# A change to a kernel

A Trainium2 kernel in raw Bass. Each change is traced through the code before it is run; then its result is given, and at the end why.

## The inputs

From the reference program:

~~~python
D_MODEL = 1024
BATCH = 1
SEQ = 256
DEPTH = 2
N_MIXERS = 2
N_A = (DEPTH + 1) // 2
N_B = DEPTH // 2
SSM_EXPAND = 2
D_INNER = SSM_EXPAND * D_MODEL
SSM_HEAD_DIM = 64
SSM_HEADS = D_INNER // SSM_HEAD_DIM
SSM_GROUPS = 8
SSM_HPG = SSM_HEADS // SSM_GROUPS
SSM_STATE = 128
CONV_K = 4
CONV_DIM = D_INNER + 2 * SSM_GROUPS * SSM_STATE
SSM_IN_DIM = D_INNER + CONV_DIM + SSM_HEADS
NORM_GROUP = D_INNER // SSM_GROUPS
CHUNK = 128
DT_MIN = 0.001
DT_MAX = 0.1
MLA_HEADS = 16
Q_LORA = 384
KV_LORA = 256
QK_NOPE = 64
QK_ROPE = 32
V_DIM = 64
QK_DIM = QK_NOPE + QK_ROPE
MLA_IN_DIM = Q_LORA + KV_LORA + QK_ROPE
ROPE_THETA = 10000.0
Q_BLOCK = 128
D_FF = 2816
EPS = 1e-6
N_A_LAYERS = DEPTH // 2
N_B_LAYERS = DEPTH - N_A_LAYERS
CONV_WIDTH = 3
N_HEADS = 8
HEAD_DIM = 64
ATT_WIDTH = N_HEADS * HEAD_DIM
RMS_EPS = 1e-6
_drawn_inputs = setup_inputs
def setup_inputs(seed=0):
    out = dict(first_inputs(seed))
    for name, value in second_inputs(seed + 1).items():
        if name != "x":
            out[name + "_2"] = value
    return out
def setup_inputs(seed=0):
    import zlib
    import numpy as np
    out = dict(_drawn_inputs(seed))
    spreads = {}
    factors = {'mla_q_a_norm': 7.234,
     'mla_kv_a_norm': 4.603,
     'mla_q_norm': 7.662,
     'mla_k_norm': 7.533,
     'norm_a_2': 3.686,
     'norm_kv_2': 8.0,
     'norm_b_2': 8.0,
     'norm_f_2': 2.858}
    for name, (base, spread) in spreads.items():
        noise = np.random.default_rng([zlib.crc32(name.encode()), seed]).standard_normal(out[name].shape)
        drawn = base * np.exp(spread * noise) if base else spread * noise
        out[name] = __import__('jax').numpy.asarray(drawn.astype(out[name].dtype))
    for name, factor in factors.items():
        out[name] = (out[name] * factor).astype(out[name].dtype)
    return out
~~~

## The kernel

This version passes the check below. Parts that the changes do not touch are left out, as marked.

~~~python
from contextlib import ExitStack
import numpy as np
import concourse.bass as bass
from concourse import mybir
P = 128
T = 256
TB = T // P
D = 1024
KD = D // P
FF = 2816
KF = FF // P
CW = 256
# ... lines 13 to 22 left out
QK = NOPE + ROPE
# ... lines 24 to 44 left out
PAIRED = (2, 4, 6, 8)
# ... lines 46 to 54 left out
def down_unit_at(order, n):
    at = order.index(n)
    return at + sum(m in PAIRED for m in order[:at])
# ... lines 58 to 71 left out
def weight_norm(u):
    def first(name):
        return sum(len(UNITS_OF[before.rstrip("0123")]) for before in PHASES[:PHASES.index(name)])
    n = u - first("stick")
    if 0 <= n < 8:
        return [(512 * k, 512 * k + 512, (NORM_KV, NORM_B)[n // 4] + 4 * (n % 2) + k) for k in range(4)]
    n = u - first("mamba") - 25
# ... lines 79 to 83 left out
MAMBA_TURNS = {"dt": 1, "acs": 1, "btok": 1, "xs": 1, "cb": 1, "y": 1, "decay": 0, "state": 0, "g": TB}
# ... lines 85 to 116 left out
def mamba_slots(n):
    found = []
    if n == 0:
        found.append(("dt", 0))
    if n == 8:
        found.append(("acs", 0))
    if n in (4, 6):
        found.append(("btok", (n - 4) // 2))
    if n in (12, 14, 16, 18):
        found.append(("xs", (n - 12) // 2))
    if n >= 21:
        found.append(("g", n - 21))
    if 12 <= n < 14 + G:
        found.append(("cb", n - 12))
    for name, first in (("y", 13), ("decay", 12), ("state", 13)):
        if 0 <= n - first < G:
            found.append((name, n - first))
    return found
# ... lines 135 to 147 left out
def program(nc, t, out):
# ... lines 149 to 153 left out
    with ctx:
        def sem(name):
            return ctx.enter_context(nc.semaphore(name))
        def sb(name, shape, dt=F32):
            return ctx.enter_context(nc.sbuf_tensor(name, shape, dt))
        def overlaid(*specs):
            with ExitStack() as inner:
                return [inner.enter_context(nc.sbuf_tensor(*s)) for s in specs]
# ... lines 162 to 166 left out
        xT_hi, xT_lo = overlaid(("xT_hi", [P, KD, T], F32R), ("xT_lo", [P, KD, T], F32R))
        _, t1, _, t2 = overlaid(("_x1", [P, 5 * T], F32), ("t1", [P, 512], F32), ("_x2", [P, 6 * T], F32),
# ... lines 169 to 183 left out
        newton, rot = overlaid(("newton", [P, 2, MH], F32), ("rot", [P, 4, HALF], F32))
# ... lines 185 to 197 left out
        hT_hi, hT_lo = overlaid(("hT_hi", [P, KF, T], F32R), ("hT_lo", [P, KF, T], F32R))
        BT, CT, Btok, conv, E, xdt, xdtd, state, dtT = overlaid(
# ... lines 200 to 202 left out
        k_tok, qT, kT = overlaid(("k_tok", [P, TB, MH, QK], F32), ("qT", [P, MH, T], F32),
                                 ("kT", [P, MH, T], F32))
        (o_tok,) = overlaid(("o_tok", [P, TB, MH * VD], F32))
        (squares,) = overlaid(("squares", [P, TB, MH, QK], F32))
        zr1, _, zn0, zr0, _, zn1 = overlaid(
# ... lines 208 to 212 left out
        sg, h, junk, xn = overlaid(("sg", [P, TB, CW], F32), ("h", [P, TB, CW], F32),
                                   ("junk", [P, D], F32), ("xn", [P, TB, D], F32))
        (sz, _, ys, xsT, off, dtv, dta, dte, dt, ea, dA, nacs, eacs, dend, gss, gms, grs, sz0) = overlaid(
# ... lines 216 to 221 left out
        (kv_tok, q_tok, proj, lss, lms, lrs, kr, rope_a, rope_b, qss, qrs, kss, krs, nbias, pinv, kcol) = overlaid(
# ... lines 223 to 228 left out
        (_, pm, _, pT) = overlaid(
            ("_kv", [P, TB, MH, NOPE + VD + 1], F32), ("pm", [P, 3, 512], F32),
            ("_q1", [P, MH, QK], F32), ("pT", [P, 2, 512], F32))
        (c_sb, g_sb, v_sb, y_sb, _, ct, ft) = overlaid(
            ("c_sb", [P, T], F32), ("g_sb", [P, T], F32), ("v_sb", [P, T], F32), ("y_sb", [P, T], F32),
            ("_xn2", [P, D + TB * D], F32), ("ct", [P, TB, 512], F32), ("ft", [P, 4, T], F32))
        (s_kT, _, s_v, s_qT, s_g, og) = overlaid(
            ("s_kT", [P, 4, T], F32), ("_xn", [P, D + TB * D], F32), ("s_v", [P, TB, AW], F32),
            ("s_qT", [P, 4, T], F32), ("s_g", [P, 4, T], F32), ("og", [P, 2, T], F32))
        (f_gain,) = overlaid(("f_gain", [P, D], F32))
# ... lines 239 to 245 stand in the diff
            ("causal", [P, P], F32), ("strict", [P, P], F32))
        sb("region_g", [P, 9024])
        def psum(name, n):
            return ctx.enter_context(nc.psum_tensor(name, [P, n, 512], F32))
        acc = psum("acc", 4)
        tr = psum("tr", 2)
        aux = psum("aux", 2)
# ... lines 253 to 255 left out
        raw_landed = [sem(f"raw_landed{i}") for i in range(RING)]
        hi_ready = sem("hi_ready")
        lo_ready = sem("lo_ready")
        unit_used = sem("unit_used")
        half_done = sem("half_done")
        t_made = sem("t_made")
# ... lines 262 to 267 stand in the diff
        acc_read = [sem(f"acc_read{i}") for i in range(4)]
        turned = sem("turned")
        turn_hi = sem("turn_hi")
        tr_read = [sem(f"tr_read{i}") for i in range(2)]
        x_landed = [[sem(f"x_landed{b}{half}") for half in range(2)] for b in range(TB)]
        norms_landed = sem("norms_landed")
# ... lines 274 to 286 left out
        dve_chain = sem("dve_chain")
# ... lines 288 to 354 left out
        def acc_free(inst, p, b, n=1):
            inst.then_inc(acc_read[2 * (p % 2) + b], n)
        def turn_done(eng, k, more=0):
            eng.wait_ge(tr_read[k % 2], k // 2 + 1 + more)
        def turn_free(inst, k):
            inst.then_inc(tr_read[k % 2], 1)
        def col(n):
            return cols[:, n // P, n % P:n % P + 1]
        def z_banks(pl, odd):
            return (acc[:, 2 * (pl % 2):2 * (pl % 2) + 2, :] if odd else tr), aux[:, odd, :]
# ... lines 365 to 401 left out
        def _(sp):
# ... lines 403 to 406 left out
            def load(u, pieces, lap=None):
                if lap is not None:
# ... lines 409 to 508 left out
        def _(pe):
# ... lines 510 to 516 left out
            def claim_turn(k, more=0):
                if k >= 2:
                    turn_done(pe, k - 2, more)
# ... lines 520 to 525 left out
            def input_turn(name, tb, half):
                src = x if unscaled(name) else xn
                if src is xn:
# ... lines 529 to 540 left out
            def first_step(unit_part):
                k = c.turn - 2
                for half in range(2):
                    turn_done(pe, k + half)
# ... lines 545 to 547 left out
                for half in range(2):
                    turn_done(pe, k + 2 + half)
                    unit_part(half, 1)
            def scaled_step(quarter, between=lambda: None):
                k = c.turn - 2
                turn_done(pe, k)
                quarter(0, 0)
                quarter(1, 0)
                turn_done(pe, k + 1)
# ... lines 557 to 561 left out
                turn_done(pe, k + 2)
                quarter(0, 1)
                quarter(1, 1)
                turn_done(pe, k + 3)
                quarter(2, 1)
                quarter(3, 1)
            def token_unit(u, p, k0, nk, kt, width, lap=0, tbs=(0, 1), source=(xT_hi, xT_lo), at=0, done=True, mark=None,
                           stride=None, first=0):
                if first:
                    pe.wait_ge(first_lo, first)
# ... lines 572 to 659 left out
            def ffn(f):
# ... lines 661 to 665 left out
                if u0 == 0:
                    k = c.turn - 2
                    def piece(u, part, tb):
                        token_unit(u, p0, 4 * u + 2 * part, 2, KD, 512, tbs=(tb,), done=part == 1 and tb == 1,
                                   at=FIRST * part, first=0 if part else u + 1)
                    turn_done(pe, k)
                    piece(0, 0, 0)
                    turn_done(pe, k + 1)
# ... lines 674 to 678 left out
                    turn_done(pe, k + 2)
                    piece(1, 0, 0)
                    turn_done(pe, k + 3)
# ... lines 682 to 706 left out
                def seven(n, u, p):
                    first, last = n == PAIRED[0], n == PAIRED[-1]
# ... lines 709 to 719 left out
                    turn_done(pe, k0 + n)
                    pe.wait_ge(s_lo_ready, f * (NC // 2) + n // 2 + 1)
                    if first and f == 0:
                        pe.wait_ge(cols_ready, len(row_tiles))
                    elif first:
                        pe.wait_ge(parts_read, f)
                    product(aux[:, 0, :], *rows(0, 0), *block(u, 0), first, last)
# ... lines 727 to 729 left out
                    product(aux[:, 1, :], *row_sum(2), *block(u + 1, 2), first, last)
                    if first:
                        claim_turn(kq)
                    inst = product(tr[:, kq % 2, :], *row_sum(1), *block(u + 1, 0), first, last)
                    if last:
                        inst.then_inc(turned, 1)
                    if first:
                        claim_turn(kp)
                    inst = product(tr[:, kp % 2, :], *row_sum(0), *block(u + 1, 1), first, last)
# ... lines 739 to 741 left out
                sum_units((hT_hi, hT_lo), KF, lambda n: turn_done(pe, k0 + n),
                          middle=lambda: h_turn(k0 + NC - 1), order=down_order(c.next), paired=seven)
            def mamba():
                pe.wait_ge(consts, 9)
                pe.wait_ge(masks_ready, 1)
                def gate_part(quarter, tb):
                    half, second = quarter // 2, quarter % 2
                    token_unit(c.unit + half, c.pair, 2 * quarter, 2, KD, 512, tbs=(tb,), at=FIRST * second,
                               done=tb == 1 and second == 1)
# ... lines 751 to 770 left out
                def small(n, only=None):
                    for name, g in mamba_slots(n):
# ... lines 773 to 800 left out
                        elif name == "xs":
# ... lines 802 to 806 left out
                            for j in range(4):
                                last = pe.transpose(aux[:, 1, j * P:(j + 1) * P], xsT[:, j, P:T], ident[:])
# ... lines 809 to 823 left out
                        elif name == "y":
                            claim_turn(k)
                            pe.wait_ge(xdt_ready, g + 1)
                            turn_done(pe, cb_turn[g])
# ... lines 828 to 834 left out
                        elif name == "state":
# ... lines 836 to 838 left out
                            pe.matmul(aux[:, 0, 0:GW], Btok[:, g, :], xdtd[:], start=True, stop=True)\
# ... lines 840 to 863 left out
                def gated_ready(n):
                    if n in (1, 2, 4):
                        small(22 + (1, 2, 4).index(n))
                    for tb in range(TB):
                        turn_done(pe, g_turn[n // 2] + tb)
                sum_units((hT_hi, hT_lo), DI // P, gated_ready)
            def mla():
# ... lines 871 to 873 left out
                def block(u, s, tb, k0, nk, first, last, width, source, at=0, stride=None):
                    pe.wait_ge(lo_ready, u + 1)
                    p, b = mla_bank(s)
                    if first:
# ... lines 878 to 880 left out
                    for kk in range(nk):
                        w = slice(kk * stride + at, kk * stride + at + width)
                        inst = product(bank(p0 + p, b)[:, 0:width], source[0][:, k0 + kk, ts], source[1][:, k0 + kk, ts],
                                       w_hi[:, u % RING, w], w_lo[:, u % RING, w],
                                       first and kk == 0, last and kk == nk - 1)
                    return inst
                both = (xT_hi, xT_lo)
                def proj_turn(tb, j):
                    acc_done(pe, p0 + mla_bank(2 * tb + j)[0], j)
                    first, n = ((0, 3), (3, 2))[j]
                    turn([(m * P, proj[:, tb, (first + m) * P:(first + m + 1) * P]) for m in range(n)],
# ... lines 892 to 900 left out
                turn_done(pe, k_in)
# ... lines 902 to 905 left out
                turn_done(pe, k_in + 1)
# ... lines 907 to 910 left out
                turn_done(pe, k_in + 2)
# ... lines 912 to 917 left out
                turn_done(pe, k_in + 3)
# ... lines 919 to 924 left out
                for tb in range(TB):
                    for j in range(2):
                        turn_done(pe, k0 + MLA_TURNS["p", tb, j])
# ... lines 928 to 941 left out
                def scores(r):
# ... lines 943 to 946 left out
                    turn_done(pe, k0 + MLA_TURNS["q", tb, h0 // 4])
                    for kb in range(tb + 1):
                        turn_done(pe, k0 + MLA_TURNS["k", kb, h0 // 4])
# ... lines 950 to 960 left out
                def values(r):
                    tb, h0, nh = mla_round(r)
                    turn_done(pe, k0 + MLA_TURNS["t", r])
                    if r >= 2:
                        pe.wait_ge(o_read, r - 1)
                    for j in range(nh):
                        for kb in range(tb + 1):
                            at = (j * (tb + 1) + kb) * P
                            last = pe.matmul(aux[:, r % 2, j * (VD + 1):(j + 1) * (VD + 1)], pT[:, r % 2, at:at + P],
# ... lines 970 to 976 left out
                def out_part(n, tb, kk):
                    u, p = u0 + 8 + n, p0 + SUM_PAIR[tb]
                    pe.wait_ge(lo_ready, u + 1)
                    turn_done(pe, k0 + MLA_TURNS["o", 4 * tb + n])
# ... lines 981 to 1191 left out
            def turn_rows(n, count):
                pe.transpose(aux[:, n == 0, n % 4 * P:n % 4 * P + count], rows[0:count, n, :],
                             ident[0:count, 0:count]).then_inc(cols_turned, 1)
            def keep_busy(n):
                for _ in range(n):
                    pe.matmul(aux[:, 0, 0:P], ident[:], ident[:], start=True, stop=True)
# ... lines 1198 to 1211 left out
        def _(act):
# ... lines 1213 to 1218 left out
            def split(u, lap=None):
# ... lines 1220 to 1223 left out
                elif lap is None:
# ... lines 1225 to 1231 left out
                if norm is None:
                    inst = act.activation(w_hi[:, u % RING, 0:n], raw[:, u % RING, 0:n], ACT.Copy)
                else:
                    for a, b, n in norm:
                        inst = act.activation(w_hi[:, u % RING, a:b], raw[:, u % RING, a:b], ACT.Copy, scale=col(n))
# ... lines 1237 to 1241 left out
            def high(dst, at, k, scale, last):
                inst = act.activation(dst, tr[:, k % 2, at:at + P], ACT.Copy, scale=scale)
                if last:
                    inst.then_inc(turn_hi, 1)
            def split_first(u, part):
# ... lines 1247 to 1251 left out
                for half in range(n):
                    at = slice(part * FIRST + half * FIRST // n, part * FIRST + (half + 1) * FIRST // n)
                    act.activation(w_hi[:, u, at], raw[:, u, at], ACT.Copy).then_inc(hi_ready if part else first_hi, 1)
# ... lines 1255 to 1268 left out
            def input_high(tb):
                for half in range(2):
                    act.wait_ge(turned, c.turn + 1)
                    if not unscaled(c.name):
                        act.activation(xT_hi[:, 4 * half:4 * half + 4, tb * P:(tb + 1) * P],
                                       heads(tr[:, c.turn % 2, :], 4), ACT.Copy).then_inc(turn_hi, 1)
# ... lines 1275 to 1317 left out
            def sums(units, parts=None):
                c.unit += units
                c.pair += 2
                if parts:
                    split_to(c.unit)
                    parts()
                split_to(c.unit + (1 if c.next in SCALED else 2))
            def ffn(f):
# ... lines 1326 to 1330 left out
                def gate(n, lap=0):
                    act.wait_ge(unit_used, lap * 4 + (u0 + 2 * n + 2))
                    for tb in range(TB):
                        act.activation(sg[:, tb, :], bank(p0 + n, tb)[:, 0:CW], ACT.Silu,
                                       scale=rstd[:, tb:tb + 1]).then_inc(gated, 1)
                def hidden_high(n, at, lap=0):
                    k = k0 + n
                    act.wait_ge(turned, lap * 2 + (k + 1))
                    act.activation(hT_hi[:, bass.ds(at, 2), :].rearrange("p f t -> p (f t)"), tr[:, k % 2, :],
                                   ACT.Copy).then_inc(turn_hi, 1)
                def row_copy(i):
                    act.wait_ge(turned, i * 2 + (k0 + 1))
                    act.activation(s_sum[:, bass.ds(i, 1), 2 * P:].rearrange("p a (b t) -> p (a b) t", b=2),
                                   heads(tr[:, k0 % 2, :], 4)[:, 1:4:2, :], ACT.Copy)
                def row_sums_high(i):
                    act.wait_ge(s_made, i + (f * (NC // 2) + 1))
                    act.activation(s_hi[:, bass.ds(i, 1), :].rearrange("p f t -> p (f t)"),
                                   s_sum[:, bass.ds(i, 1), :].rearrange("p f t -> p (f t)"), ACT.Copy)\
# ... lines 1349 to 1355 stand in the diff
                        for v in range(2):
                            split(u0 + 4 + 2 * j + v, 4 * i)
                        if j == 0:
                            row_copy(i)
                        hidden_high(j, i * 4 + 2 * j, i)
                        if j == 0:
# ... lines 1362 to 1372 left out
            def mamba():
# ... lines 1374 to 1378 left out
                for tb in range(TB):
# ... lines 1380 to 1383 left out
                    acc_free(act.activation(dtT[0:NH, tb * P:(tb + 1) * P], bank(c.pair + 1, tb)[0:NH, 0:P],
                                            ACT.Copy), c.pair + 1, tb)
# ... lines 1386 to 1389 left out
                def time_steps():
# ... lines 1391 to 1393 left out
                    link(act.activation(dte[:], dta[:], ACT.Exp, scale=-1.0))
# ... lines 1395 to 1400 left out
                def small(n):
                    slots = []
                    for name, g in mamba_slots(n):
                        slots.append((name, g, c.turn))
                        c.turn += MAMBA_TURNS[name]
                    for name, g, k in sorted(slots, key=lambda slot: slot[0] != "decay"):
                        if name == "acs":
                            act.wait_ge(turned, k + 1)
                            act.activation(eacs[:], tr[:, k % 2, NH:2 * NH], ACT.Exp)
                            act.activation(dend[:], tr[:, k % 2, (TB + 1) * P:(TB + 1) * P + NH], ACT.Exp, scale=-1.0)
                            sums = tr[:, k % 2, 0:TB * NH].rearrange("p (b n) -> p b n", b=TB)
                            act.activation(nacs[:], sums, ACT.Copy, scale=-1.0)
                            turn_free(act.activation(dtT[0:NH, :], tr[0:NH, k % 2, P:P + T], ACT.Copy), k)
                            turn_done(act, k)
                            act.dma_start(decay_rows[:, :], dtT[0:NH, :]).then_inc(sums_stored, 16)
                        elif name == "btok":
                            act.wait_ge(turned, k + 1)
                            turn_free(act.activation(Btok[:, 4 * g:4 * g + 4, :].rearrange("p g n -> p (g n)"),
                                                     tr[:, k % 2, :], ACT.Copy), k)
                        elif name == "xs":
                            act.wait_ge(turned, k + 1)
                            turn_free(act.activation(ys[:, 0, 512 * g:512 * (g + 1)], tr[:, k % 2, :], ACT.Copy), k)
                            act.wait_ge(xs_made, g + 1)
                            act.activation(ys[:, 1, 512 * g:512 * (g + 1)], aux[:, 1, :], ACT.Copy).then_inc(xs_read, 1)
# ... lines 1425 to 1435 left out
                        elif name == "state":
                            act.wait_ge(state_made, g + 1)
                            act.activation(state[:], aux[:, 0, 0:GW], ACT.Copy).then_inc(state_read, 1)
# ... lines 1439 to 1441 left out
                        elif name == "g":
                            for tb in range(TB):
                                act.wait_ge(turned, k + tb + 1)
                                act.activation(hT_hi[:, 4 * g:4 * g + 4, tb * P:(tb + 1) * P],
                                               heads(tr[:, (k + tb) % 2, :], 4), ACT.Copy).then_inc(turn_hi, 1)
                def first_tap(s):
                    act.wait_ge(unit_used, u0 + 2 * s + 2)
                    p = p0 + s
                    if s < 8:
                        if s:
                            act.wait_ge(conv_done, s)
                        for ft in range(4):
                            tile = conv_tile(s) + ft
                            act.activation(conv[:, ft, :], bank(p, ft // 2)[:, ft % 2 * T:(ft % 2 + 1) * T],
                                           ACT.Identity, scale=col(P + 3 * 32 + tile),
# ... lines 1457 to 1513 left out
            def mla():
# ... lines 1515 to 1519 left out
                def read_proj(tb, part):
# ... lines 1521 to 1528 left out
                    acc_free(act.activation(proj[:, tb, at:at + width], bank(p0 + p, b)[:, 0:width], ACT.Copy,
                                            scale=rstd[:, tb:tb + 1]), p0 + p, b)
# ... lines 1531 to 1544 left out
                def read_q(tb, n):
# ... lines 1546 to 1551 left out
                    acc_free(act.activation(q_tok[:, tb].rearrange("p h d -> p (h d)")[:, 512 * n:512 * (n + 1)],
                                            bank(p0 + p, b), ACT.Copy, scale=lrs[:, tb, 0:1]), p0 + p, b)
# ... lines 1554 to 1558 left out
                def read_kv(tb, m):
# ... lines 1560 to 1565 left out
                    acc_free(act.activation(kv_tok[:, tb, 4 * m:4 * m + 4, 0:NOPE + VD], heads(bank(p0 + p, b), 4),
                                            ACT.Copy, scale=lrs[:, tb, 1:2]), p0 + p, b)
# ... lines 1568 to 1580 left out
                def read_turn(kind, tb, quad):
# ... lines 1582 to 1584 left out
                    if kind == "q":
                        inst = act.activation(qT[0:QK, 4 * quad:4 * quad + 4, tb * P:(tb + 1) * P], src, ACT.Copy)
                    else:
                        inst = act.activation(kT[0:QK, 4 * quad:4 * quad + 4, tb * P:(tb + 1) * P], src, ACT.Copy,
                                              scale=kcol[0:QK, :])
                    turn_free(inst, k)
# ... lines 1591 to 1601 left out
                def read_weights(r):
# ... lines 1603 to 1606 left out
                    turn_free(act.activation(pT[:, r % 2, :], tr[:, k % 2, :], ACT.Copy), k)
                def out_high(n):
# ... lines 1609 to 1611 left out
                    act.activation(xT_hi[:, 2 * m:2 * m + 2, tb * P:(tb + 1) * P], heads(tr[:, k % 2, 0:2 * P], 2),
                                   ACT.Copy).then_inc(turn_hi, 1)
# ... lines 1614 to 1691 left out
            def short_conv():
                layer_input()
                for tb in range(TB):
# ... lines 1695 to 1698 left out
                    acc_free(act.activation(ct[:, tb, :], bank(c.pair, tb), ACT.Copy), c.pair, tb)
                    split_to(c.unit + 4)
                for f in range(KD + 1):
                    if f == 1:
                        k = c.turn
                        act.wait_ge(turned, k + 1)
                        turn_free(act.activation(ft[:, :, 0:P], heads(tr[:, k % 2, :], 4), ACT.Copy), k)
                        turn_done(act, k)
                        turn_done(act, k + 1)
                        c.turn += 2
                        act.activation(g_sb[:], ft[:, 3, :], ACT.Silu).then_inc(gate_ready, 1)
                    elif f:
# ... lines 1711 to 1713 left out
                        act.activation(c_sb[:], bank(p, 0)[:, T:2 * T], ACT.Copy)
                        act.activation(g_sb[:], bank(p, 1)[:, T:2 * T], ACT.Silu).then_inc(gate_ready, 1)
                    split_to(c.unit + 2 * f + 4)
                    if f:
                        act.wait_ge(y_ready, f)
                        act.activation(hT_hi[:, f - 1, :], y_sb[:], ACT.Copy).then_inc(yT_hi_ready, 1)
# ... lines 1720 to 1722 left out
            def stick():
                layer_input()
                for n in range(3):
# ... lines 1726 to 1731 left out
                    acc_free(act.activation(dst, bank(p, 0), ACT.Copy, scale=0.125 if n == 2 else 1.0), p, 0)
# ... lines 1733 to 1741 left out
                for two in range(4):
# ... lines 1743 to 1749 left out
                    if two % 2:
                        act.wait_ge(z_size, 2 * two + 2)
                        exped = act.activation(zn[two // 2][:], zn[two // 2][:], ACT.Exp, scale=-1.0)
# ... lines 1753 to 1774 left out
                def out_high(j):
                    act.wait_ge(og_ready, j + 1)
                    act.activation(xT_hi[:, j, :], og[:, j % 2, :], ACT.Copy).then_inc(oT_hi_ready, 1)
# ... lines 1778 to 1785 left out
            def rotation():
# ... lines 1787 to 1790 left out
                act.activation(causal_b[:], causal[:], ACT.Copy)
                act.activation(strict_b[:], strict[:], ACT.Copy).then_inc(masks_ready, 1)
# ... lines 1793 to 1796 left out
            act.activation(ident_b[:], ident[:], ACT.Copy)
# ... lines 1798 to 1802 left out
        def _(dve):
            c = Place()
            linked = [0]
            def note(inst):
                linked[0] += 1
                inst.then_inc(dve_chain, 1)
                return linked[0]
            def link(inst):
                dve.wait_ge(dve_chain, note(inst))
            def split(u, lap=0):
# ... lines 1813 to 1817 left out
                if u + 1 in made:
                    for at in (slice(0, 512), slice(2 * 512, 4 * 512)):
                        inst = dve.tensor_tensor(w_lo[:, u % RING, at], raw[:, u % RING, at],
                                                 w_hi[:, u % RING, at].bitcast(F32), ALU.subtract)
                elif norm is None:
                    inst = dve.tensor_tensor(w_lo[:, u % RING, 0:n], raw[:, u % RING, 0:n],
                                             w_hi[:, u % RING, 0:n].bitcast(F32), ALU.subtract)
                else:
                    for a, b, n in norm:
                        inst = dve.scalar_tensor_tensor(w_lo[:, u % RING, a:b], raw[:, u % RING, a:b], col(n),
                                                        w_hi[:, u % RING, a:b].bitcast(F32), ALU.mult, ALU.subtract)
# ... lines 1829 to 1841 left out
            def split_half(u, half):
                at = slice(half * UNIT // 2, (half + 1) * UNIT // 2)
                dve.wait_ge(hi_ready, u + 1)
                inst = dve.tensor_tensor(w_lo[:, u % RING, at], raw[:, u % RING, at], w_hi[:, u % RING, at].bitcast(F32),
                                         ALU.subtract)
# ... lines 1847 to 1849 left out
            def low(dst, hi, at, k, scale, last):
                inst = dve.scalar_tensor_tensor(dst, tr[:, k % 2, at:at + P], scale, hi.bitcast(F32),
                                                ALU.mult, ALU.subtract)
                if last:
                    turn_free(inst, k)
            def input_low(name, tb, halves=(0, 1)):
                for half in halves:
                    c.high += 1
                    dve.wait_ge(turn_hi, c.high)
                    if not unscaled(name):
                        at = (slice(None), slice(4 * half, 4 * half + 4), slice(tb * P, (tb + 1) * P))
                        turn_free(dve.tensor_tensor(xT_lo[at], heads(tr[:, c.turn % 2, :], 4), xT_hi[at].bitcast(F32),
                                                    ALU.subtract), c.turn)
# ... lines 1863 to 1900 left out
            def last_sums(scale):
                for n, (tb, nh) in enumerate(((0, 0), (0, 1), (1, 0), (1, 1))):
# ... lines 1903 to 1906 left out
                    xs = x[:, tb, 512 * nh:512 * (nh + 1)]
                    acc_free(dve.scalar_tensor_tensor(xs, bank(c.pair + tb, nh), scale, xs, ALU.mult, ALU.add),
                             c.pair + tb, nh)
                    if n >= 2:
                        result(n - 2)
            def sums(units, scale, parts=None):
                c.unit += units
                c.sums += 1
# ... lines 1915 to 1928 stand in the diff
                if c.next == "end":
                    last_sums(scale)
                else:
                    dve.wait_ge(half_done, c.sums)
                    add(0, 0)
# ... lines 1934 to 1952 left out
            def ffn(f):
# ... lines 1954 to 1964 left out
                def hidden_low(n, at, lap=0):
                    k = k0 + n
                    dve.wait_ge(turn_hi, lap * 2 + (h0 + n + 1))
                    turn_free(dve.tensor_tensor(
                        hT_lo[:, bass.ds(at, 2), :].rearrange("p f t -> p (f t)"), tr[:, k % 2, :],
                        hT_hi[:, bass.ds(at, 2), :].rearrange("p f t -> p (f t)").bitcast(F32), ALU.subtract), k)
                def row_sums(i):
# ... lines 1972 to 1975 left out
                    dve.tensor_tensor(s[0], blocks[:, 0:2, :], s[4], ALU.subtract).then_inc(s_chain, 1)
                    dve.wait_ge(s_chain, i * 2 + (f * (NC // 2) * 2 + 1))
                    dve.tensor_tensor(s[2], s[1], blocks[:, 0:1, :], ALU.subtract).then_inc(s_chain, 1)
                    dve.wait_ge(s_chain, i * 2 + (f * (NC // 2) * 2 + 2))
                    dve.tensor_tensor(s[3], blocks[:, 2:3, :], s[2], ALU.add).then_inc(s_made, 1)
                def row_sums_low(i):
                    dve.wait_ge(s_hi_ready, i + (f * (NC // 2) + 1))
                    low, full, high = (v[:, bass.ds(i, 1), :].rearrange("p f t -> p (f t)") for v in (s_lo, s_sum, s_hi))
                    dve.tensor_tensor(low, full, high.bitcast(F32), ALU.subtract).then_inc(s_lo_ready, 1)
# ... lines 1985 to 2010 stand in the diff
                        for v in range(2):
                            split(u0 + 4 + 2 * j + v, 4 * i)
                        if j == 0:
                            row_sums(i)
                        hidden_low(j, i * 4 + 2 * j, i)
# ... lines 2016 to 2029 left out
                sums(DOWN, 0.5, add_parts)
            def mamba():
# ... lines 2032 to 2036 left out
                def time_steps(k):
# ... lines 2038 to 2041 left out
                    turn_free(inst, k)
                    turn_done(dve, k)
# ... lines 2044 to 2050 left out
                def small(n, conv_step=None):
                    for name, g in mamba_slots(n):
                        k = c.turn
                        c.turn += MAMBA_TURNS[name]
                        if name == "dt":
                            dt_turn.append(k)
                        elif name == "cb":
                            cb_turn[0] = k
                            dve.wait_ge(turned, k + 1)
                            if g >= 2:
                                if g == 2:
                                    turn_done(dve, acs_turn[0])
# ... lines 2063 to 2065 left out
                            if g >= G:
                                turn_free(inst, k)
                                turn_done(dve, k)
                            elif g >= 2:
                                dve.wait_ge(dve_chain, note(inst))
# ... lines 2071 to 2076 left out
                            if conv_step is not None:
                                taps(conv_step, 0)
                        elif name == "decay":
# ... lines 2080 to 2085 left out
                            turn_free(inst, k)
                        elif name == "y":
                            dve.wait_ge(turned, k + 1)
                            v = ys[:, :, g * GW:(g + 1) * GW]
                            turn_free(dve.tensor_tensor(v, tr[:, k % 2, :].rearrange("p (b c) -> p b c", b=TB), v,
                                                        ALU.add), k)
                            if conv_step is not None:
# ... lines 2093 to 2101 left out
                        elif name == "g":
                            for tb in range(TB):
# ... lines 2104 to 2106 left out
                                turn_free(dve.tensor_tensor(hT_lo[at], heads(tr[:, (k + tb) % 2, :], 4),
                                                            hT_hi[at].bitcast(F32), ALU.subtract), k + tb)
                            if g == 0:
                                split_to(u0 + 24)
                def taps(s, b):
                    p = p0 + s
                    last = {}
                    for tap in (2, 1, 0):
                        for ft in (2 * b, 2 * b + 1):
                            if tap == 2:
                                dve.wait_ge(tap_ready, 4 * s + 2 * b + 2)
                            else:
                                dve.wait_ge(dve_chain, last[ft])
# ... lines 2120 to 2124 left out
                            if tap:
                                last[ft] = note(inst)
# ... lines 2127 to 2163 left out
            def mla():
# ... lines 2165 to 2219 left out
                def read_turn(kind, tb, quad):
# ... lines 2221 to 2228 left out
                    turn_free(inst, k)
# ... lines 2230 to 2235 left out
                def read_weights(r):
# ... lines 2237 to 2240 left out
                    turn_free(dve.tensor_copy(pT[:, r % 2, :], tr[:, k % 2, :]), k)
                def out_norm(r):
                    tb, h0, nh = mla_round(r)
                    dve.wait_ge(o_ready, r + 1)
                    o = heads(aux[:, r % 2, 0:nh * (VD + 1)], nh)
# ... lines 2246 to 2249 left out
                def out_low(n):
# ... lines 2251 to 2255 left out
                    turn_free(dve.tensor_tensor(xT_lo[at], heads(tr[:, k % 2, 0:2 * P], 2), xT_hi[at].bitcast(F32),
                                                ALU.subtract), k)
                def residual(tb):
                    p = p0 + SUM_PAIR[tb]
                    for nh in range(2):
                        xs = x[:, tb, 512 * nh:512 * (nh + 1)]
                        acc_free(dve.tensor_tensor(xs, bank(p, nh), xs, ALU.add), p, nh, 1 if tb else 5)
# ... lines 2263 to 2334 left out
            def short_conv():
                layer_input()
                split_to(c.unit + 4)
                for f in range(KD + 1):
                    if f:
                        p = c.pair + f - 1
                        if f == 1:
                            k = c.turn
                            dve.wait_ge(turned, k + 2)
                            turn_free(dve.tensor_copy(ft[:, :, P:T], heads(tr[:, (k + 1) % 2, :], 4)), k + 1)
                            c.turn += 2
                            dve.wait_ge(gate_ready, f)
                            turn_done(dve, k)
                            turn_done(dve, k + 1)
# ... lines 2349 to 2365 left out
                    if f:
                        dve.wait_ge(yT_hi_ready, f)
                        dve.tensor_tensor(hT_lo[:, f - 1, :], y_sb[:], hT_hi[:, f - 1, :].bitcast(F32), ALU.subtract)\
# ... lines 2369 to 2372 left out
            def stick():
# ... lines 2374 to 2409 left out
                for j in range(SH // 2):
# ... lines 2411 to 2418 left out
                    inst = dve.tensor_tensor(xT_lo[:, j, :], og[:, j % 2, :], xT_hi[:, j, :].bitcast(F32), ALU.subtract)
# ... lines 2420 to 2425 left out
            def copy_columns(n, count):
                dve.wait_ge(cols_turned, n + 1)
                dve.tensor_copy(cols[:, n, 0:count], aux[:, n == 0, n % 4 * P:n % 4 * P + count]).then_inc(cols_ready, 1)
# ... lines 2429 to 2444 left out
            def split_first(u, part):
                n = 2 if (u, part) == (0, 0) else 1
                for half in range(n):
# ... lines 2448 to 2452 left out
                    inst = dve.tensor_tensor(w_lo[:, u, at], raw[:, u, at], w_hi[:, u, at].bitcast(F32), ALU.subtract)
# ... lines 2454 to 2474 left out
        def _(pool):
# ... lines 2476 to 2522 left out
            def mamba():
                norm(by_half=(0, 1))
                c.turn += 4
                def small(n):
                    for name, g in mamba_slots(n):
                        k = c.turn
                        c.turn += MAMBA_TURNS[name]
                        if name == "xs":
# ... lines 2531 to 2533 left out
                        elif name == "y":
                            turn_done(pool, xs_turn[g // 2])
# ... lines 2536 to 2562 left out
                for n in range(22):
                    if n == 11:
                        segments(0)
                    small(n)
                    if 12 <= n < 11 + G:
                        segments(n - 11)
                    if n >= 18 and n < 21:
                        gated_norm(n - 18)
                gated_norm(3)
            def mla():
                norm()
                p0 = sum({"ffn": NC + 2, "mam": 15}[name[:3]] for name in PHASES[:PHASES.index("mla")])
                pool.wait_ge(small_landed, SMALLS)
                pool.wait_ge(rope_act, 1)
                g1 = q_gain[:, NOPE:NOPE + HALF].unsqueeze(1).to_broadcast([P, TB, HALF])
                g2 = q_gain[:, NOPE + HALF:].unsqueeze(1).to_broadcast([P, TB, HALF])
                for table, at, v, w in ((rope_a, 0, cos, g1), (rope_a, HALF, cos, g2),
                                        (rope_b, 0, sin, g2), (rope_b, HALF, sin, g1)):
# ... lines 2581 to 2585 left out
                for tb in range(TB):
# ... lines 2587 to 2601 left out
                    pool.tensor_tensor(x1, rot[:, 0, :], rot[:, 1, :], ALU.subtract)
                    link(pool.tensor_tensor(x2, rot[:, 2, :], rot[:, 3, :], ALU.add))
                def rotate(tb):
# ... lines 2605 to 2617 left out
                    pool.tensor_tensor(q[:, :, 0:HALF], r1[:, :, 0:HALF], r2[:, :, 0:HALF], ALU.subtract)
# ... lines 2619 to 2625 left out
                    link(pool.tensor_copy(k_tok[:, tb, :, NOPE:], kr[:, tb, :].unsqueeze(1).to_broadcast([P, MH, ROPE])))
                for tb in range(TB):
                    pool.wait_ge(k_rooted, tb + 1)
                    for quad in range(4):
                        hs = slice(4 * quad, 4 * quad + 4)
                        pool.tensor_tensor(k_tok[:, tb, hs, 0:NOPE], kv_tok[:, tb, hs, 0:NOPE],
# ... lines 2632 to 2637 stand in the diff
                norm(by_half=(0, 1))
                norm(by_half=(1,))
            run = {"mamba": mamba, "mla": mla, "conv": short_conv, "stick": stick}
            for name in c.layers():
                if name[:3] == "ffn":
                    norm()
# ... lines 2644 to 2649 stand in the diff
       "ssm_conv_b", "ssm_dt_bias", "ssm_a_log", "ssm_d", "ssm_norm_w", "ssm_w_out", "mla_w_in",
       "mla_q_a_norm", "mla_kv_a_norm", "mla_w_q_b", "mla_w_kv_b", "mla_q_norm", "mla_k_norm", "mla_w_out",
       "norm_a_2", "w_in_a_2", "conv_a_2", "w_out_a_2", "norm_kv_2", "w_kv_2", "norm_b_2", "w_in_b_2",
       "w_out_b_2", "norm_f_2"]
def kernel(**inputs):
# ... lines 2655 to 2666 left out
~~~

## The check

Each version is built for the chip and then run in the instruction-level simulator with its race detector on. The run must end, and the outputs must be finite and agree with the reference within bounds. A version can fail by a data race, a semaphore race, a deadlock, NaN or inf, wrong values, a read of memory that it has not written, or a refusal by the build. The simulator fills memory that was never written with NaN and refuses most reads of bytes that still belong to an earlier tile. The race detector takes semaphore waits and drains, with what follows from them, as order. Queue order serves between TensorE's matmuls and transposes, except in the row-tile case below; on another engine it does not order a compute instruction's write after an earlier compute instruction's read, whatever the distance. It also counts as data races, when nothing orders them, two engines on one PSUM bank and 32-partition quadrant, reads included; two matmuls from different row tiles of one tiling mode into one bank and quadrant; and two Pool instructions in which different Q7 cores both read or both write the same 16 partitions, the cores being counted from each operand's start partition. A wait on an engine's compute instruction covers its earlier compute instructions. Most reads of SBUF or PSUM bytes last written under another tensor's name are refused, padding included.

## Change 1, to the kernel above

~~~diff
--- before.py
+++ after.py
@@ -239,7 +239,7 @@
         _, s_hi, s_lo = overlaid(("_s1", [P, 22 * P], F32), ("s_hi", [P, NC // 2, 4 * P], F32R),
                                  ("s_lo", [P, NC // 2, 4 * P], F32R))
         _, s_sum = overlaid(("_s2", [P, 22 * P + NC // 2 * 4 * P], F32), ("s_sum", [P, NC // 2, 4 * P], F32))
-        (part_sum,) = overlaid(("part_sum", [P, 4, 512], F32))
+        _, part_sum = overlaid(("_s3", [P, 42 * P], F32), ("part_sum", [P, 4, 512], F32))
         _, in_gain = overlaid(("_g1", [P, 8000], F32), ("in_gain", [P, D], F32))
         (_, rows, causal, strict) = overlaid(
             ("_junk2", [P, 2 * D], F32), ("rows", [P, 4, P], F32),
@@ -262,6 +262,8 @@
         s_chain = sem("s_chain")
         s_made = sem("s_made")
         parts_copied = sem("parts_copied")
+        part_made = sem("part_made")
+        part_added = sem("part_added")
         s_hi_ready = sem("s_hi_ready")
         s_lo_ready = sem("s_lo_ready")
         parts_read = sem("parts_read")
@@ -1349,7 +1351,7 @@
                         .then_inc(s_hi_ready, 1)
                 def copy_part():
                     act.wait_ge(turned, c.turn - 1)
-                    act.activation(part_sum[:, 0, :], aux[:, 0, :], ACT.Copy).then_inc(parts_copied, 1)
+                    act.activation(part_sum[:, 0, :], aux[:, 0, :], ACT.Copy, scale=0.5).then_inc(parts_copied, 1)
                 with act.Fori(0, NC // 2) as i:
                     for j in range(2):
                         gate(j, i)
@@ -1915,14 +1917,17 @@
                 if c.sums == 1:
                     for landed_x in x_landed[0] + x_landed[1]:
                         dve.wait_ge(landed_x, 16)
+                added = None
                 if parts:
                     split_to(c.unit)
-                    parts()
+                    added = parts()
                     if c.next not in SCALED:
                         split_to(c.unit + 1)
                 else:
                     split_to(c.unit + (1 if c.next in SCALED else 2))
                 def add(tb, nh):
+                    if added:
+                        added(tb, nh)
                     xs = x[:, tb, 512 * nh:512 * (nh + 1)]
                     acc_free(dve.scalar_tensor_tensor(xs, bank(c.pair + tb, nh), scale, xs, ALU.mult, ALU.add),
                              c.pair + tb, nh)
@@ -1985,26 +1990,23 @@
                 def add_parts():
                     k = c.turn - 2
                     p6, q5, p7 = aux[:, 1, :], tr[:, k % 2, :], tr[:, (k + 1) % 2, :]
-                    def half(v, tb, nh):
-                        xs = x[:, tb, 512 * nh:512 * (nh + 1)]
-                        return dve.scalar_tensor_tensor(xs, v, 0.5, xs, ALU.mult, ALU.add)
+                    v, d, w, e = (part_sum[:, n, :] for n in range(4))
+                    x11 = x[:, 0, 0:512]
                     dve.wait_ge(turned, k + 2)
                     dve.wait_ge(parts_copied, f + 1)
-                    v, w, d, e = (part_sum[:, n, :] for n in range(4))
-                    half(v, 0, 0)
-                    first = note(dve.tensor_tensor(v, p6, v, ALU.add))
-                    dve.wait_ge(dve_chain, first)
-                    second = note(dve.tensor_tensor(w, p7, v, ALU.add))
-                    third = note(dve.tensor_tensor(d, q5, v, ALU.subtract))
-                    dve.wait_ge(dve_chain, second)
-                    turn_free(half(w, 1, 0), k + 1)
-                    fourth = note(dve.tensor_tensor(e, q5, w, ALU.subtract))
-                    dve.wait_ge(dve_chain, third)
-                    turn_free(half(d, 0, 1), k)
-                    dve.wait_ge(dve_chain, fourth)
-                    inst = half(e, 1, 1)
-                    inst.then_inc(parts_read, 1)
+                    corner = note(dve.tensor_tensor(x11, x11, v, ALU.add))
+                    dve.scalar_tensor_tensor(v, p6, 0.5, v, ALU.mult, ALU.add).then_inc(parts_read, 1)
                     dve.wait_ge(parts_read, f + 1)
+                    dve.scalar_tensor_tensor(d, q5, 0.5, v, ALU.mult, ALU.subtract).then_inc(part_made, 1)
+                    turn_free(dve.scalar_tensor_tensor(w, p7, 0.5, v, ALU.mult, ALU.add), k + 1)
+                    turn_done(dve, k + 1)
+                    turn_free(dve.scalar_tensor_tensor(e, q5, 0.5, w, ALU.mult, ALU.subtract), k)
+                    def added(tb, nh):
+                        if (tb, nh) == (0, 0):
+                            dve.wait_ge(dve_chain, corner)
+                        else:
+                            dve.wait_ge(part_added, 3 * f + 2 * tb + nh)
+                    return added
                 with dve.Fori(0, NC // 2) as i:
                     for j in range(2):
                         hidden(j, i)
@@ -2632,6 +2634,15 @@
                                            krs[:, tb, hs].unsqueeze(2).to_broadcast([P, 4, NOPE]), ALU.mult)\
                             .then_inc(k_scaled, 1)
                 c.turn += 4 + len(MLA_TURNS)
+            def add_parts(f):
+                d, w, e = (part_sum[:, n, :] for n in (1, 2, 3))
+                for tb, nh, part in ((0, 1, d), (1, 0, w), (1, 1, e)):
+                    if part is d:
+                        pool.wait_ge(part_made, f + 1)
+                    else:
+                        turn_done(pool, c.turn - 1 if part is w else c.turn - 2)
+                    xs = x[:, tb, 512 * nh:512 * (nh + 1)]
+                    pool.tensor_tensor(xs, xs, part, ALU.add).then_inc(part_added, 1)
             def short_conv():
                 norm(by_half=(0, 1))
             def stick():
@@ -2644,6 +2655,7 @@
                     if name == "ffn0":
                         small_loads()
                     c.turn += 4 + NC + 2
+                    add_parts(int(name[3]))
                 else:
                     run[name]()
 INS = ["x", "positions", "norm_w", "ffn_w_gate", "ffn_w_up", "ffn_w_down", "ssm_w_in", "ssm_conv_w",
~~~

### Trace

1. The hunks, in order.
   - `part_sum` moves behind a `_s3` pad of 42·P fp32.
   - Two semaphores, `part_made` and `part_added`, are new.
   - ACT `copy_part` gains `scale=0.5`.
   - DVE `sums` keeps what `parts()` returns and calls `added(tb, nh)` inside `add`.
   - DVE `add_parts` is rewritten: it adds one part to x itself, makes d, w and e in `part_sum`, and moves `parts_read` and both `turn_free` calls.
   - Pool gains `add_parts(f)`, called after each ffn, which waits on `part_made` and on `tr_read` through `c.turn`.

2. Placement. NC is FF/CW = 11, so NC//2 = 5. `s_hi` holds words 22P to 42P and `s_lo` 42P to 62P. `s_sum` also starts at 42P, so it shares its words with `s_lo`. `part_sum` is 4·512 = 16P, so it now lies at 42P to 58P (words 5376 to 7424). That ends inside `region_g` (9024) and below `in_gain` at 8000. It covers `s_lo` indices 0 to 3.

3. Can PE still be reading those `s_lo` rows when ACT writes part 0? `copy_part` waits `turned >= c.turn - 1`, the `turned` of the `kq` product. The `kp` product is still to come. The paired units are 2, 4, 6, 8, and the wait `n // 2 + 1` ties them to indices 1 to 4. The last, n = 8, belongs to index 4 at 58P to 62P, outside `part_sum`. The Trainium skill on TensorE states that matmuls start and complete in program order, so earlier units' reads are finished. The exact `row_sum` slice is in left-out lines; the printed wait agrees with this indexing.

4. Names on those bytes. ACT writes `part_sum[:, 0]` before DVE reads it, and DVE writes parts 1, 2 and 3 before the intended Pool reads. In the next ffn the bytes become `s_sum` and `s_lo` again, written before use. No missing writer appears, provided Pool's waits hold.

5. Arithmetic. v starts as 0.5·aux0 and `x11` takes it. Then v = 0.5·p6 + v, d = 0.5·q5 − v, w = 0.5·p7 + v, e = 0.5·q5 − w. These are the halves of the old four sums, landing in (0,0), (0,1), (1,0) and (1,1). The values agree.

6. Legality. Each new DVE instruction has one PSUM input and one SBUF input. Pool touches only `x` and `part_sum`, both SBUF, starting at partition 0. Nothing is refused here.

7. DVE order. `corner` reads v and the next instruction writes v with no wait between. By the stated rule queue order does not cover a write after a read on this engine. The removed lines `half(v, 0, 0)` and then `tensor_tensor(v, p6, v, ALU.add)` have the same shape in a version that passes, so this pair cannot be settled as a new fault. It stays open as a secondary suspicion. The read of new v by d and w is ordered by `dve.wait_ge(parts_read, f + 1)`, and e's read of w by `turn_done(dve, k + 1)`.

8. Release of banks. `turn_free(..., k)` now sits on e, the last reader of q5, and k+1 sits on w, the only reader of p7. `parts_read` sits on the only reader of p6, and aux0's reader was covered by `parts_copied`. PE's `pe.wait_ge(parts_read, f)` therefore still protects aux.

9. DVE's final adds. The waits are 3f+1, 3f+2 and 3f+3 for (0,1), (1,0) and (1,1), and Pool increments in that order. (0,0) waits on `corner`. `last_sums` never calls `added`, but it runs only when `c.next == "end"`. The printed names put conv and stick last, so no ffn should reach it. No cycle appears: Pool needs only DVE instructions issued before the waits.

10. Pool's waits. d waits `part_made >= f + 1`, which is exact. w and e use `turn_done(pool, c.turn - 1)` and `c.turn - 2`, so Pool's own `c.turn` must equal DVE's. In an ffn both advance by 4 + NC + 2 = 17. For ffn0 `c.turn` is 17, k = 15; w waits `tr_read[0] >= 9` and e waits `tr_read[1] >= 8`. Those match DVE's increments if ffn0 comes first, which `u0 == 0` in PE's ffn suggests.

11. Does the count survive mamba? `mamba_slots` gives `("g", n - 21)` for n >= 21, and `MAMBA_TURNS["g"]` is TB = 2. PE runs `small(22 + (1, 2, 4).index(n))`, so slots 22, 23 and 24 exist, for g = 1, 2, 3. That is 6 further turns, and DVE and ACT count them as they serve them. Pool's mamba runs `for n in range(22)`, which ends at n = 21 and counts only g = 0. After the loop stands only `gated_norm(3)`, whose body is left out; no printed Pool line adds the missing 6.

12. The effect. The `rstrip("0123")` and the 0.5 residual point to four ffns, with at least one after mamba. There Pool's `c.turn` is 6 low. The parity is unchanged, so the same semaphore is taken, but the threshold is 3 low. With a true k+1 = K, Pool asks for K//2 − 2 where w's own increment gives K//2 + 1. PE's `claim_turn` already required K//2 before writing p7, so Pool's wait is met before w is computed.

13. Could another wait cover it? Pool's last real order is `part_made`, on d. DVE issues w and e after d, and a wait on d covers only earlier instructions. So DVE's writes of `part_sum[:, 2]` and `[:, 3]` and Pool's reads are unordered. The first Pool add probably gives w time to finish, so values may come out right, but the detector takes only waits as order. Earlier Pool code needed exact turns inside mamba before the g slots (`xs_turn`), where a later shortfall would do no harm.

14. Weighing. Placement, arithmetic, operands, bank release and DVE's waits hold on the printed lines. The fault met first is Pool reading w and e in the first ffn after mamba on a stale turn count, an unordered pair on every schedule. The left-out `gated_norm` and `Place.layers` could restore the count, which is the remaining doubt. The forecast is a data race.

Verdict before the run: it fails with a data race (chance of passing: 30 in 100).

### Result

The version failed with a data race.

~~~text
RaceCondition: Single-core race (core 0)
READ(part_sum) without proper synchronization with prior op WRITE(part_sum) which is DVE instruction #504, but this READ is only synchronized with DVE instructions through #503.
Prior Instruction I-9161 : DVE TensorScalarPtr out=[dt.float32@part_sum_set+1024:[[2048, 128], [1, 512]]] in=[dt.float32@tr_set+512:[[1024, 128], [1, 512]], 0.5, dt.float32@part_sum_set:[[2048, 128], [1, 512]]] op0=AluOpType.mult reverse0=False op1=AluOpType.add reverse1=False apply_transpose=False is_tensor_scalar_addr=False is_scalar_tensor_tensor=True is_tensor_tensor_scan=False negate_second_output=False  update:S[tr_read1]++1
Current Instruction I-10405 :  PL TensorTensor wait:S[tr_read1]>=33 out=[dt.float32@x_set+1024:[[2048, 128], [1, 512]]] in=[dt.float32@x_set+1024:[[2048, 128], [1, 512]], dt.float32@part_sum_set+1024:[[2048, 128], [1, 512]]] op=AluOpType.add  update:S[part_added]++1
~~~

## Trying a fix

Steps 11 and 12. Pool's own wait, `tr_read1` >= 33, fits `ffn1`: Pool counts 17 + 32 + 17 = 66, the true total is 72, and `w` (DVE #504, a `tr_read1` update) needs 36. Adding g turns 1 to 3 to Pool's mamba also cures `e` and later ffns.

~~~diff
--- before.py
+++ after.py
@@ -2572,4 +2572,5 @@
                         gated_norm(n - 18)
                 gated_norm(3)
+                c.turn += 3 * TB
             def mla():
                 norm()
~~~

With 6 more turns Pool waits for `tr_read1` >= 36 and `tr_read0` >= 36 in `ffn1`, the increments on `w` and `e`, so both reads are ordered. An ffn after `mla` then depends on `4 + len(MLA_TURNS)`; an excess there would deadlock and a shortfall of two or more turns would race. A left-out Pool line that uses `c.turn` could also now wait differently. The first ffn evidently ran without a report, which favours the rest of the change. Chance of passing: 84 in 100.

The patched version passed the check.

The pass, and the message's 33, bear out the shortfall of six. The patch cures the fault: Pool's wait becomes exact, and nothing of the change is given up. The literal `3 * TB` repeats what `mamba_slots` yields for n = 22 to 24, so new slots there would need it changed. The name `ffn1` rests on left-out `PHASES`. The patched version was not run on a chip.

## Why change 1 failed

The deciding rule, from the check's text: only semaphore waits and drains, with what follows from them, order two engines, and a wait covers nothing issued after the instruction that it waits for. Before the change ACT wrote part 0 and DVE alone read the parts, behind its `parts_copied` and `dve_chain` waits; Pool read none. The Trainium skill's overview calls unsynchronised concurrent access a real hazard, so a chip could add a stale w.

The trace in hindsight. The forecast was right. Steps 11 to 13 decided it: the missing turns, the threshold 3 low, and a wait on d that does not cover w.

Step 6 is false in "Each new DVE instruction has one PSUM input and one SBUF input": `corner` adds `x11` and v, both in SBUF. Its conclusion on legality is unharmed. Step 13's "the detector takes only waits as order" leaves out drains, which the check also counts; nothing of either kind ordered w before Pool's read, so the step's conclusion holds.

The first result settles the doubt of step 14: the threshold in the message matches a count that no left-out line restored. The open suspicion of step 7, v overwritten after `corner` reads it, stands unchanged in the patched version and was not flagged; for the chip that settles nothing.

Step 3 rested on an unseen `row_sum` slice, step 9 on a left-out phase order, and steps 10 and 12 on inferred phases.

To carry over. When an engine is newly made to wait on a semaphore through its own running turn counter, recount that counter through every earlier phase against the engine that increments, including slots its loop never visits.
